# A change to a kernel

A Trainium2 kernel in Tile. Each change is traced through the code before it is run; then its result is given, and at the end why.

## The inputs

From the reference program:

~~~python
D_MODEL = 1024
BATCH = 1
SEQ = 256
DEPTH = 2
CTX_LEN = 256
GRID_W = 64
N_HEADS = 16
HEAD_DIM = D_MODEL // N_HEADS
D_FF = 2816
N_MIXERS = 2
NA_KH_MAX = 8
NA_KW = 16
NA_QC = 16
NA_KBW = 2 * NA_KW
CONV_W = 3
ROPE_BASE = 10000.0
N_MOD = 9
N_NA_LAYERS = (DEPTH + N_MIXERS - 1) // N_MIXERS
N_CONV_LAYERS = DEPTH // N_MIXERS
DN_ALPHA = (2.0 * DEPTH) ** 0.25
DN_BETA = (8.0 * DEPTH) ** -0.25
LN_EPS = 1e-6
kernel_name = "hybrid_natten_shortconv_deepnorm_dit"
_drawn_inputs = setup_inputs
def setup_inputs(seed: int = 0) -> dict:
    key = jax.random.key(seed)
    ks = jax.random.split(key, 16)
    D, F = D_MODEL, D_FF
    def nrm(k, shape, s):
        return jax.random.normal(k, shape, jnp.float32) * s
    return {
        "x": nrm(ks[0], (BATCH, SEQ, D), 1.0),
        "c": nrm(ks[1], (BATCH, D), 1.0),
        "ctx": nrm(ks[2], (BATCH, CTX_LEN, D), 1.0),
        "c_ctx": nrm(ks[3], (D,), 1.0),
        "ada_w": nrm(ks[4], (DEPTH, D, N_MOD * D), 0.5 * D ** -0.5),
        "ada_b": nrm(ks[5], (DEPTH, N_MOD * D), 0.02),
        "ln_g": 1.0 + nrm(ks[6], (DEPTH, 3, D), 0.02),
        "ln_b": nrm(ks[7], (DEPTH, 3, D), 0.02),
        "ffn_w_in": nrm(ks[8], (DEPTH, 2, D, 2 * F), D ** -0.5),
        "ffn_w_out": nrm(ks[9], (DEPTH, 2, F, D), DN_BETA * F ** -0.5),
        "na_w_qkv": nrm(ks[10], (N_NA_LAYERS, D, 3 * D), D ** -0.5),
        "na_w_out": nrm(ks[11], (N_NA_LAYERS, D, D), DN_BETA * D ** -0.5),
        "na_rpb": nrm(ks[12], (N_NA_LAYERS, N_HEADS, 2 * NA_KH_MAX - 1, 2 * NA_KW - 1), 0.1),
        "sc_w_in": nrm(ks[13], (N_CONV_LAYERS, D, 3 * D), D ** -0.5),
        "sc_conv": nrm(ks[14], (N_CONV_LAYERS, CONV_W, D), CONV_W ** -0.5),
        "sc_w_out": nrm(ks[15], (N_CONV_LAYERS, D, D), DN_BETA * D ** -0.5),
    }
def setup_inputs(seed=0):
    import zlib
    import numpy as np
    out = dict(_drawn_inputs(seed))
    spreads = {}
    factors = {'ctx': 200.0, 'ada_b': 4.438, 'na_rpb': 64.0, 'c_ctx': 8.0}
    for name, (base, spread) in spreads.items():
        noise = np.random.default_rng([zlib.crc32(name.encode()), seed]).standard_normal(out[name].shape)
        drawn = base * np.exp(spread * noise) if base else spread * noise
        out[name] = jnp.asarray(drawn.astype(out[name].dtype))
    for name, factor in factors.items():
        out[name] = (out[name] * factor).astype(out[name].dtype)
    return out
~~~

## The kernel

This version passes the check below.

~~~python
from contextlib import ExitStack
from itertools import islice
import concourse.bass as bass
import concourse.tile as tile
from concourse import mybir
from concourse.masks import make_identity
from concourse._compat import with_exitstack
F32 = mybir.dt.float32
F32R = mybir.dt.float32r
AF = mybir.ActivationFunctionType
ALU = mybir.AluOpType
AX = mybir.AxisListType
PSUM = bass.MemoryType.PSUM
P = 128
D = 1024
FF = 2816
KC = D // P
NH = 16
HD = 64
ALPHA = float((2.0 * 2) ** 0.25)
EPS = 1e-6
NP = FF // 256
UK = 2
KU = KC // UK
UN = UK * 512
NACT = 38
S2 = 7
WB = (4, 5, 5)
PB = {"mm": 3, "at": 3, "tp": 2}
W_EARLY = 40
ADA_LATE = 20
LN_EARLY = 60
LEAD = 5
TAIL = 3
XAT = 1
A_LAG = 2
A_PRE = 2
NX_AT = 2
R0 = 2.4
R1 = 2.9
R2 = 1.9
R3 = 1.0
LN_LAG = (5, 5)
LT_LAG = (5, 5)
F0_LAG = (5, 5, 6, 7)
G_LAG = 4
ROPE_EARLY = 70
S_EARLY = 40
V_LAG = 1
AHEAD = 3
P_EARLY = 70
V_EARLY = 70
W_HI = 2
W_LO = 2
NA = (1, 2, 1, 0, 0, 0)
NB = (2, 2, 1, 0, 0, 0)
E0 = (0,)
E2 = (0, 5, 7)
@with_exitstack
def backbone_kernel(
    ctx: ExitStack,
    tc: tile.TileContext,
    x, c, ctxt, c_ctx, ada_w, ada_b, ln_g, ln_b,
    ffn_w_in, ffn_w_out, na_w_qkv, na_w_out, na_rpb_rev,
    sc_w_in, sc_conv, sc_w_out, rope_tab, win_mask, out,
):
    nc = tc.nc
    sync = nc.sync
    cp = ctx.enter_context(tc.tile_pool(name="cp", bufs=1))
    wp = ctx.enter_context(tc.tile_pool(name="wp", bufs=3))
    ap = ctx.enter_context(tc.tile_pool(name="ap", bufs=NACT))
    sp = ctx.enter_context(tc.tile_pool(name="sp", bufs=2))
    pp = ctx.enter_context(tc.tile_pool(name="pp", bufs=4, space=PSUM))
    ctx.enter_context(tc.manual_schedule(engines={mybir.EngineType.PE}))
    phase = tc.tile_pool(name="ph0", bufs=1)
    hp = phase.__enter__()
    uid = [0]
    w_early = [0]
    ext = [1, 0]
    ada_late = [0]
    def nm(s):
        uid[0] += 1
        return f"{s}_{uid[0]}"
    def act(dt=F32, s="a"):
        return ap.tile([P, 512], dt, tag="act", name=nm(s))
    def bank(tag, s):
        return pp.tile([P, 512], F32, tag=tag, bufs=PB[tag], name=nm(s))
    def mmb(s="mm", t=0):
        return bank("at" if t % 2 else "mm", s)
    def tpb(s="tp"):
        return bank("tp", s)
    def split(src, hi, lo):
        nc.scalar.activation(hi, src, AF.Copy)
        nc.vector.tensor_tensor(out=lo, in0=src, in1=hi.bitcast(F32), op=ALU.subtract)
    clock = [0]
    waiting = []
    background = [None, 0.0, 0.0]
    class Late:
        def __init__(self, n, fn):
            self.due, self.fn, self.val, self.done = clock[0] + n, fn, None, False
            waiting.append(self)
        def get(self):
            if not self.done:
                self.done = True
                waiting.remove(self)
                self.val = self.fn()
            return self.val
    def settle():
        while waiting:
            waiting[0].get()
    def bg_step():
        with tc.high_priority(offset=-ada_late[0]):
            if next(background[0], 0) == 0:
                background[0] = None
    def tick(n=1):
        clock[0] += n
        for w in [w for w in waiting if w.due <= clock[0]]:
            w.get()
        background[2] += background[1] * n
        while background[0] is not None and background[2] >= 1:
            background[2] -= 1
            bg_step()
    def set_background(gen, rate):
        background[:] = [gen, rate, 0.0]
    def drain():
        while background[0] is not None:
            bg_step()
    def mmu(ps, ops, first, last):
        n = len(ops)
        for i, (lh, ll, rh, rl) in enumerate(ops):
            nc.tensor.matmul(ps, lh, rh, start=first and i == 0, stop=False)
            nc.tensor.matmul(ps, lh, rl, start=False, stop=False)
        for i, (lh, ll, rh, rl) in enumerate(ops):
            nc.tensor.matmul(ps, ll, rh, start=False, stop=last and i == n - 1)
    def wunit(srcs, kn, s):
        raw = wp.tile([P, UN], F32, tag="wr", bufs=WB[0], name=nm(s + "r"))
        ext[1] += 1
        if ext[0] and ext[1] % (5 + ext[0]) in (E0 if ext[0] == 1 else E2):
            hi = hp.tile([P, UN], F32R, tag="whx", bufs=ext[0], name=nm(s + "h"))
            lo = hp.tile([P, UN], F32R, tag="wlx", bufs=ext[0], name=nm(s + "l"))
        else:
            hi = wp.tile([P, UN], F32R, tag="wh", bufs=WB[1], name=nm(s + "h"))
            lo = wp.tile([P, UN], F32R, tag="wl", bufs=WB[2], name=nm(s + "l"))
        rv, hv, lv = (t[:, :kn * 512].rearrange("p (a b) -> p a b", a=kn) for t in (raw, hi, lo))
        with tc.high_priority(offset=w_early[0]):
            for src, c in srcs:
                sync.dma_start(rv[:, :, c:c + src.shape[2]], src)
            m = kn * 512
            for a in range(0, m, m // W_HI):
                nc.scalar.activation(hi[:, a:a + m // W_HI], raw[:, a:a + m // W_HI], AF.Copy)
            for a in range(0, m, m // W_LO):
                b = a + m // W_LO
                nc.vector.tensor_tensor(out=lo[:, a:b], in0=raw[:, a:b], in1=hi[:, a:b].bitcast(F32), op=ALU.subtract)
        return hv, lv
    def wrows(w, r0, n, c0, s):
        src = w[r0:r0 + n * P, c0:c0 + 512].rearrange("(k p) n -> p k n", p=P)
        return wunit([(src, 0)], n, s)
    def wpair(w, u, c0, c1, s):
        if c1 == c0 + 256:
            return wrows(w, u * UK * P, UK, c0, s)
        src = w[u * UK * P:(u + 1) * UK * P, :].rearrange("(k p) n -> p k n", p=P)
        return wunit([(src[:, :, c0:c0 + 256], 0), (src[:, :, c1:c1 + 256], 256)], UK, s)
    ident = cp.tile([P, P], F32, tag="ident", name="ident")
    make_identity(nc, ident)
    lnc = cp.tile([P, 2], F32, tag="lnc", name="lnc")
    nc.gpsimd.memset(lnc[:, 0:1], EPS)
    nc.gpsimd.memset(lnc[:, 1:2], -0.5)
    cst = cp.tile([P, KC, 32], F32, tag="cst", name="cst")
    nc.vector.memset(cst, 0.0)
    warm = cp.tile([1, 1], F32, tag="warm", name="warm")
    nc.gpsimd.memset(warm, 0.0)
    nc.scalar.activation(warm, warm, AF.Silu)
    crow = cp.tile([16, P], F32, tag="crow", name="crow")
    sync.dma_start(crow[0:8], c[0].rearrange("(a b) -> a b", b=P))
    sync.dma_start(crow[8:16], c_ctx.rearrange("(a b) -> a b", b=P))
    pt = tpb("ctp")
    nc.tensor.transpose(pt[:, 0:16], crow, ident[0:16, 0:16])
    nc.scalar.activation(cst[:, :, 0:2], pt[:, 0:16].rearrange("p (v k) -> p k v", v=2), AF.Silu)
    ones = cp.tile([P, 32], F32, tag="ones", name="ones")
    nc.vector.memset(ones, 1.0)
    sel = cp.tile([P, 4], F32, tag="sel", name="sel")
    idv = ident.rearrange("p (o m e) -> p o m e", o=2, m=2)
    sv = sel.rearrange("p (m v) -> p m v", m=2)
    nc.vector.tensor_tensor(out=sv, in0=idv[:, 0, :, 0:2], in1=idv[:, 1, :, 0:2], op=ALU.add)
    nc.vector.tensor_tensor(out=sv, in0=sv, in1=idv[:, 0, :, 2:3].to_broadcast([P, 2, 2]), op=ALU.add)
    win_sb = cp.tile([P, 64], F32, tag="wmask", name="wmask")
    rope = cp.tile([P, 2, 4, HD], F32, tag="rope", name="rope")
    scr = [tc.dram_tile([2, 9 * D], F32, name=f"scr{i}") for i in range(2)]
    xscr = tc.dram_tile([2 * P, D], F32, name="xscr")
    bias_rows = []
    def ada(vecs):
        acc = {}
        for l, m in dict.fromkeys((l, m) for l, m, _ in vecs):
            for k in range(KC):
                w = hp.tile([P, D], F32, tag="ar", bufs=3, name=nm("ar"))
                sync.dma_start(w, ada_w[l, k * P:(k + 1) * P, m * D:(m + 1) * D])
                for i, vec in enumerate(vecs):
                    if vec[:2] != (l, m):
                        continue
                    if k == 0:
                        a = hp.tile([P, D], F32, tag="acc", bufs=2, name=nm("acc"))
                        acc[i] = [a[:, 0:512], a[:, 512:D]]
                    sc = cst[:, k, vec[2]:vec[2] + 1]
                    for h in range(2):
                        src, a = w[:, h * 512:(h + 1) * 512], acc[i][h]
                        if k == 0:
                            nc.vector.tensor_scalar(a, src, sc, None, op0=ALU.mult)
                        else:
                            nc.vector.scalar_tensor_tensor(out=a, in0=src, scalar=sc, in1=a,
                                                           op0=ALU.mult, op1=ALU.add)
                yield 1
        n = 2 * len(vecs)
        if not bias_rows:
            bias_rows.append(hp.tile([P, 512], F32, tag="adab", name=nm("adab")))
            nc.gpsimd.memset(bias_rows[0], 0.0)
        bt = bias_rows[0]
        for i, (l, m, v) in enumerate(vecs):
            sync.dma_start(bt[64 * i:64 * i + 64:32], ada_b[l, m * D:(m + 1) * D].rearrange("(a b) -> a b", b=512))
        yield 1
        yield 1
        yield 1
        rows = hp.tile([P, 512], F32, tag="adar", name=nm("adar"))
        ps = tpb("ada")
        for i in range(len(vecs)):
            for h in range(2):
                j = 2 * i + h
                nc.tensor.matmul(ps[32 * j:32 * j + 32, :], ones, acc[i][h], start=True, stop=True)
        nc.vector.tensor_tensor(out=rows[:32 * n], in0=ps[:32 * n], in1=bt[:32 * n], op=ALU.add)
        for i, (l, m, v) in enumerate(vecs):
            sync.dma_start(scr[l][v, m * D:(m + 1) * D].rearrange("(a b) -> a b", b=512),
                           rows[64 * i:64 * i + 64:32, :])
        yield 1
    def stream(*groups):
        for g in groups:
            yield from ada(g)
    def row_bc(src, half, s, pool=None):
        t = pool(s) if pool else act(F32, s)
        sync.dma_start(t, bass.AP(src.tensor, src.offset + half * 512, [[0, P], [1, 512]]))
        return t
    def mod_rows(l, m, s):
        return [row_bc(scr[l][0, m * D:(m + 1) * D], h, s) for h in range(2)]
    def ln_rows(l, i, pool=None):
        return ([row_bc(ln_g[l, i], h, "lng", pool) for h in range(2)],
                [row_bc(ln_b[l, i], h, "lnb", pool) for h in range(2)])
    def fold_cols(l, v, m, ln):
        r = sp.tile([32, P], F32, tag="mrow", bufs=2, name=nm("mrow"))
        for i, src in enumerate((scr[l][v, (m + 1) * D:(m + 2) * D], scr[l][v, m * D:(m + 1) * D],
                                 ln_g[ln[0], ln[1]], ln_b[ln[0], ln[1]])):
            sync.dma_start(r[8 * i:8 * i + 8], src.rearrange("(a b) -> a b", b=P))
        def rest():
            ps = tpb("mcT")
            nc.tensor.transpose(ps[:, 0:32], r, ident[0:32, 0:32])
            c = sp.tile([P, 6, KC], F32, tag="gcol", bufs=2, name=nm("gcol"))
            nc.vector.tensor_copy(c[:, 0:4].rearrange("p a b -> p (a b)"), ps[:, 0:32])
            nc.vector.scalar_tensor_tensor(out=c[:, 4], in0=c[:, 0], scalar=1.0, in1=c[:, 2], op0=ALU.add, op1=ALU.mult)
            nc.vector.scalar_tensor_tensor(out=c[:, 5], in0=c[:, 0], scalar=1.0, in1=c[:, 3], op0=ALU.add, op1=ALU.mult)
            nc.vector.tensor_tensor(out=c[:, 5], in0=c[:, 5], in1=c[:, 1], op=ALU.add)
            return c[:, 4], c[:, 5]
        return Late(6, rest)
    def residual(ps, xt, gate, wgt, alpha, stats=None):
        t = sp.tile([P, 512], F32, tag="tmp", bufs=3, name=nm("res"))[:, 0:ps.shape[1]]
        nc.vector.scalar_tensor_tensor(out=t, in0=ps, scalar=wgt, in1=gate, op0=ALU.mult, op1=ALU.mult)
        if alpha is None:
            nc.vector.tensor_tensor(out=xt, in0=xt, in1=t, op=ALU.add)
        else:
            nc.vector.scalar_tensor_tensor(out=xt, in0=xt, scalar=alpha, in1=t, op0=ALU.mult, op1=ALU.add)
        if stats is not None:
            nc.vector.bn_stats(stats, xt)
    def stat_tile(n=2):
        return sp.tile([P, 3, 6], F32, tag="stats", bufs=6, name=nm("st"))[:, 0:n]
    def finish_stats(st):
        mv = sp.tile([P, 2], F32, tag="mv", bufs=6, name=nm("mv"))
        nc.vector.bn_aggr(mv, st)
        rs = sp.tile([P, 1], F32, tag="rs", bufs=6, name=nm("rs"))
        nc.gpsimd.tensor_tensor(out=rs, in0=mv[:, 1:2], in1=lnc[:, 0:1], op=ALU.add)
        nc.gpsimd.tensor_tensor(out=rs, in0=rs, in1=lnc[:, 1:2], op=ALU.pow)
        return mv, rs
    def modulated(z, mv, rs, GB, lag):
        for h in range(2):
            nc.vector.tensor_scalar(z[h], z[h], mv[:, 0:1], rs, op0=ALU.subtract, op1=ALU.mult)
        def rest():
            G, B = GB.get()
            res = []
            for h in range(2):
                ps = tpb("hT")
                for k in range(4):
                    nc.tensor.transpose(ps[:, k * P:(k + 1) * P], z[h][:, k * P:(k + 1) * P], ident)
                t = sp.tile([P, 512], F32, tag="s2", bufs=S2, name=nm("h"))
                with tc.high_priority(offset=LN_EARLY):
                    hi, lo = act(F32R, "hTh"), act(F32R, "hTl")
                    for k in range(4):
                        s, c = slice(k * P, (k + 1) * P), slice(4 * h + k, 4 * h + k + 1)
                        nc.scalar.activation(t[:, s], ps[:, s], AF.Identity, bias=B[:, c], scale=G[:, c])
                    split(t, hi, lo)
                res.append((hi, lo))
            return res
        return Late(lag, rest)
    def hsl(hT, k):
        hi, lo = hT.get()[k // 4]
        s = (k % 4) * P
        return hi[:, s:s + P], lo[:, s:s + P]
    def lead_in(np):
        r = range(KU)
        o = [(0, 0, u) for u in r] + [(0, 1, u) for u in r[:2]] + [(1, 0, u) for u in r] + [(1, 1, u) for u in r[:2]]
        o += [(t, 1, u) for u in r[2:] for t in range(2)]
        return o + [(t, p, u) for p in range(2, np) for u in r for t in range(2)]
    def panels(cols, w, hTs, order, done, s):
        units, banks = {}, {}
        for t, p, u in order:
            if (p, u) not in units:
                units[p, u] = wpair(w, u, *cols[p], s)
            if (t, p) not in banks:
                banks[t, p] = mmb(s, t)
            hi, lo = units[p, u]
            mmu(banks[t, p], [(*hsl(hTs[t], UK * u + i), hi[:, i], lo[:, i]) for i in range(UK)], u == 0, u == KU - 1)
            if u == KU - 1:
                done(p, t, banks.pop((t, p)))
            yield
            tick()
    def run(gen):
        for _ in gen:
            pass
    def gated(func, finish, s):
        part, res = {}, []
        def done(p, t, bk):
            g = sp.tile([P, 256], F32, tag="s2", bufs=S2, name=nm("sil"))
            nc.scalar.activation(g, bk[:, 0:256], func)
            nc.vector.tensor_tensor(out=g, in0=g, in1=bk[:, 256:512], op=ALU.mult)
            part[p, t] = g
            if t == 1:
                def rest():
                    ps = tpb(s)
                    for i in range(2):
                        g = part.pop((p, i))
                        for j in range(2):
                            nc.tensor.transpose(ps[:, j * 256 + i * P:j * 256 + (i + 1) * P], g[:, j * P:(j + 1) * P], ident)
                    return finish(p, ps)
                res.append(Late(G_LAG, rest))
        return done, res
    def order_skew(nu):
        u = [(n, i) for n in range(2) for i in range(nu)]
        o = []
        for i in range(len(u) + LEAD):
            if i < len(u):
                o.append((0, *u[i]))
            if i >= LEAD:
                o.append((1, *u[i - LEAD]))
        return o
    def order_last(nu):
        return order_skew(nu)[:-TAIL] + [(1, 1, u, c, c + 256) for c in (0, 256) for u in range(nu - TAIL, nu)]
    def order_late(nu):
        e = nu - 1
        banks = ((0, 0), (0, 1), (1, 0))
        o = [(t, n, u) for t, n in banks for u in range(e - 1)]
        o += [(t, n, u) for u in (e - 1, e) for t, n in banks]
        return o + [(1, 1, u) for u in range(nu)]
    def out_gemm(w, lhs, nk, order, evac, s, wrow0=0):
        nu = -(-nk // UK)
        units, banks = {}, {}
        ends = {(t, n, *c): u for t, n, u, *c in order}
        for t, n, u, *c in order:
            b = (t, n, *c)
            k0, kn = u * UK, min(UK, nk - u * UK)
            if (n, u) not in units:
                units[n, u] = wrows(w, wrow0 + k0 * P, kn, n * 512, s)
            first = b not in banks
            if first:
                banks[b] = mmb(s, t)
            hi, lo = units[n, u]
            cs = slice(*(c or (0, 512)))
            ps = banks[b][:, cs]
            mmu(ps, [(*lhs(k0 + i, t), hi[:, i, cs], lo[:, i, cs]) for i in range(kn)], first, u == ends[b])
            if u == ends[b]:
                with tc.high_priority(offset=LN_EARLY):
                    evac(t, n, ps, *c)
            yield
            tick()
    w_in, w_out = ffn_w_in[0, 0], ffn_w_out[0, 0]
    ab0 = hp.tile([P, D], F32, tag="acc", bufs=2, name="ab0")
    nc.vector.memset(ab0, 0.0)
    sync.dma_start(ab0[2:64:32], ada_b[0, 0:2 * D].rearrange("(m b) -> m b", m=2))
    xt = []
    for t in range(4):
        if t < 2:
            xt.append([act(F32, "x") for _ in range(2)])
        else:
            big = hp.tile([P, 2, 512], F32, tag="pt", bufs=4, name=nm("xc"))
            xt.append([big[:, 0], big[:, 1]])
    mcol = cp.tile([P, KC, 2, 2], F32, tag="mcol", name="mcol")
    hT0 = []
    nar = [0]
    def start_tile():
        nar[0] += 1
        if nar[0] % 5 in (2, 4):
            return hp.tile([P, 2, 512], F32, tag="pt", bufs=4, name=nm("ar")).rearrange("p a b -> p (a b)")
        return hp.tile([P, D], F32, tag="ar", bufs=3, name=nm("ar"))
    def start_step(k0, n):
        ps = tpb("ada")
        m = n * P
        kt = 512 // m
        last = KC // kt - 1
        for a in range(KC // kt):
            w = start_tile().rearrange("p (k m c) -> p k m c", k=kt, m=2)
            for i in range(2):
                sync.dma_start(w[:, :, i], bass.AP(ada_w.tensor, ada_w.offset + a * kt * P * 9 * D + i * D + k0 * P,
                                                   [[9 * D, P], [P * 9 * D, kt], [1, m]]))
            if a == (last if k0 else XAT) and k0 % 2 == 0:
                for t in range(4):
                    src = x[0] if t < 2 else ctxt[0]
                    sync.dma_start(xt[t][k0 // 4][:, k0 % 4 * P:k0 % 4 * P + 256],
                                   src[(t % 2) * P:(t % 2 + 1) * P, k0 * P:k0 * P + 256])
            for i in range(kt):
                for j in range(2):
                    o = 64 * (i % 2) + 32 * j
                    nc.tensor.matmul(ps[o:o + 32, 0:m], cst[:, a * kt + i, :], w[:, i, j, :],
                                     start=(a == 0 and i < 2), stop=(a == last and i >= kt - 2))
            if (a + 1) % (n if n == 1 else 2) == 0:
                yield
        rows = sp.tile([P, 256], F32, tag="s2", bufs=S2, name=nm("rows"))
        nc.vector.tensor_tensor(out=rows[:, 0:m], in0=ps[:, 0:m], in1=ab0[:, k0 * P:k0 * P + m], op=ALU.add)
        def xT(k):
            px = tpb("xT")
            for t in range(4):
                nc.tensor.transpose(px[:, t * P:(t + 1) * P], xt[t][k // 4][:, (k % 4) * P:(k % 4 + 1) * P], ident)
            return px
        def mod(k, px):
            t = sp.tile([P, 512], F32, tag="s2", bufs=S2, name=nm("h"))
            hi, lo = act(F32R, "h0h"), act(F32R, "h0l")
            with tc.high_priority(offset=W_EARLY):
                for v in range(2):
                    s = slice(v * 256, (v + 1) * 256)
                    nc.scalar.activation(hi[:, s], px[:, s], AF.Identity, bias=mcol[:, k, 0, v:v + 1],
                                         scale=mcol[:, k, 1, v:v + 1])
                for v in range(2):
                    s = slice(v * 256, (v + 1) * 256)
                    nc.vector.tensor_scalar(t[:, s], px[:, s], mcol[:, k, 1, v:v + 1], mcol[:, k, 0, v:v + 1],
                                            op0=ALU.mult, op1=ALU.add)
                nc.vector.tensor_tensor(out=lo, in0=t, in1=hi.bitcast(F32), op=ALU.subtract)
            hT0.append((hi, lo))
        px = xT(k0)
        yield
        pc = tpb("mc")
        for i in range(n):
            nc.tensor.matmul(pc[:, 4 * i:4 * i + 4], rows[:, i * P:(i + 1) * P], sel, start=True, stop=True)
        pv = pc[:, 0:4 * n].rearrange("p (k m v) -> p k m v", k=n, m=2)
        nc.vector.tensor_copy(mcol[:, k0:k0 + n, 0, :], pv[:, :, 0, :])
        nc.vector.tensor_scalar(mcol[:, k0:k0 + n, 1, :], pv[:, :, 1, :], 1.0, None, op0=ALU.add)
        mod(k0, px)
        yield
        if n > 1:
            mod(k0 + 1, xT(k0 + 1))
            yield
    def f0_mm(ps, units, j, z, ks):
        s = slice(z * 256 + j * P, z * 256 + (j + 1) * P)
        for k in ks:
            hi, lo = units[k // UK]
            lh, ll = hi[:, k % UK, s], lo[:, k % UK, s]
            nc.tensor.matmul(ps, lh, hT0[k][0], start=(k == 0), stop=False)
            nc.tensor.matmul(ps, ll, hT0[k][0], start=False, stop=False)
            nc.tensor.matmul(ps, lh, hT0[k][1], start=False, stop=(k == KC - 1))
    def f0_gate(bk):
        t = sp.tile([P, 512], F32, tag="s2", bufs=S2, name=nm("sil0"))
        nc.scalar.activation(t, bk[0], AF.Silu)
        nc.vector.tensor_tensor(out=t, in0=t, in1=bk[1], op=ALU.mult)
        hi, lo = act(F32R, "gh"), act(F32R, "gl")
        split(t, hi, lo)
        return hi, lo
    def w1(p, us=range(KU)):
        return [wpair(w_in, u, p * 256, FF + p * 256, "w1") for u in us]
    u0, u1 = [], []
    b0 = [[mmb("f0", z) for z in range(2)] for _ in range(2)]
    b1 = [mmb("f0", z) for z in range(2)]
    steps = ((0, 1), (1, 1), (2, 2), (4, 2), (6, 2))
    run(start_step(*steps[0]))
    for q, (k0, n) in enumerate(steps):
        nxt = start_step(*steps[q + 1]) if q < 4 else iter(())
        for g in range(6):
            if g == 0 and k0 % 2 == 0:
                u0 += w1(0, [k0 // 2])
            for _ in range((NA if q == 0 else NB)[g]):
                next(nxt, 0)
            if g == 0 and k0 % 2 == 0:
                u1 += w1(1, [k0 // 2])
            p, j, z = g // 4, g // 2 % 2, g % 2
            f0_mm((b0[j], b1)[p][z], (u0, u1)[p], j, z, range(k0, k0 + n))
        run(nxt)
    sync.dma_start(win_sb, win_mask)
    sync.dma_start(rope, rope_tab.rearrange("(t p) a b -> p t a b", p=P))
    w_early[0] = W_EARLY
    set_background(stream([(0, 2, 0), (0, 2, 1)], [(0, 3, 0), (0, 3, 1)], [(0, 4, 0), (0, 4, 1)],
                          [(0, 5, 0), (0, 6, 0)], [(0, 7, 0), (0, 8, 0)], [(1, 0, 0)]), 0.45)
    ada_late[0] = 0
    stats, gates, hTs = {}, [], {}
    GB = None
    parts = ((0, 4), (4, 8), (8, NP))
    for fh, (p0, p1) in enumerate(parts):
        gT = []
        for p in range(p0, p1):
            units = u0 if p == 0 else u1 if p == 1 else w1(p)
            for j in range(2):
                if p == 0:
                    bk = b0[j]
                elif p == 1 and j == 0:
                    bk = b1
                else:
                    bk = []
                    for z in range(2):
                        bk.append(mmb("f0", z))
                        for k in range(0, KC, 2):
                            f0_mm(bk[z], units, j, z, (k, k + 1))
                            tick()
                gT.append(f0_gate(bk))
        if fh == 0:
            for v in range(2):
                big = hp.tile([P, 2, 512], F32, tag="pt", bufs=4, name=nm("gate"))
                sync.dma_start(big.rearrange("p a b -> p (a b)"),
                               bass.AP(scr[0].tensor, scr[0][v, 2 * D:3 * D].offset, [[0, P], [1, D]]))
                gates.append([big[:, 0], big[:, 1]])
            background[1] = 0.4
            ada_late[0] = ADA_LATE
        def evac(t, n, bank, fh=fh):
            if fh < 2:
                residual(bank, xt[t][n], gates[t // 2][n], 0.5, None if fh else ALPHA)
                return
            if n == 0:
                stats[t] = stat_tile()
            residual(bank, xt[t][n], gates[t // 2][n], 0.5, None, stats[t][:, n])
            if n == 1:
                mv, rs = finish_stats(stats[t])
                hTs[t] = modulated(xt[t], mv, rs, GB[t // 2], F0_LAG[t])
        if fh == 2:
            drain()
            GB = [fold_cols(0, v, 3, (0, 0)) for v in range(2)]
        nk = 2 * (p1 - p0)
        order = [(t, n, u) for n in range(2) for t in range(4) for u in range(nk // UK)]
        run(out_gemm(w_out, lambda k, t: (gT[k][0][:, t * P:(t + 1) * P], gT[k][1][:, t * P:(t + 1) * P]),
                     nk, order, evac, "w2", wrow0=p0 * 256))
    def s2t(s):
        return sp.tile([P, 512], F32, tag="s2", bufs=S2, name=nm(s))
    def new_x(l, i, pool=None):
        lnr = ln_rows(l, i, pool)
        for t in range(2):
            for h in range(2):
                nc.vector.tensor_tensor(out=xt[t][h], in0=xt[t][h], in1=lnr[0][h], op=ALU.mult)
                nc.vector.tensor_tensor(out=xt[t][h], in0=xt[t][h], in1=lnr[1][h], op=ALU.add)
    def sub_end(w, lhs, nk, l, i, gm, wgt, nxt, s, order):
        gate = mod_rows(l, gm, "gate")
        lnr = None if nxt else ln_rows(l, i)
        GB = fold_cols(nxt[0], 0, nxt[1], (l, i)) if nxt else None
        st, hTs = {}, [None, None]
        def evac(t, n, bank, *c):
            if n == 0:
                st[t] = stat_tile(2 if nxt or t == 0 else 3)
            part = nxt is None and t == n == 1
            cs = slice(*(c or (0, 512)))
            residual(bank, xt[t][n][:, cs], gate[n][:, cs], wgt, None if c else ALPHA,
                     None if part and not c else st[t][:, n + (c[0] // 256 if c else 0)])
            if n == 1 and (not part or c and c[1] == 512):
                mv, rs = finish_stats(st[t])
                if nxt:
                    hTs[t] = modulated(xt[t], mv, rs, GB, (LN_LAG if nk > KC else LT_LAG)[t])
                else:
                    for h in range(2):
                        nc.vector.scalar_tensor_tensor(out=xt[t][h], in0=xt[t][h], scalar=mv[:, 0:1], in1=lnr[0][h],
                                                       op0=ALU.subtract, op1=ALU.mult)
                    for h in range(2):
                        nc.vector.scalar_tensor_tensor(out=xt[t][h], in0=xt[t][h], scalar=rs, in1=lnr[1][h],
                                                       op0=ALU.mult, op1=ALU.add)
                        sync.dma_start(out[0, t * P:(t + 1) * P, h * 512:(h + 1) * 512], xt[t][h])
        return out_gemm(w, lhs, nk, order, evac, s), hTs, (lambda: new_x(l, i))
    def lhs_T(tl):
        def f(k, t):
            s = (k % 2) * 256 + t * P
            g = tl[k // 2]
            hi, lo = g.get() if isinstance(g, Late) else g
            return hi[:, s:s + P], lo[:, s:s + P]
        return f
    def ffn(hTs, later, l, j, i, gm, nxt):
        def finish(p, ps):
            hi, lo = act(F32R, "gh"), act(F32R, "gl")
            split(ps, hi, lo)
            return hi, lo
        done, gT = gated(AF.Silu, finish, "gT")
        def done2(p, t, bk):
            done(p, t, bk)
            if p == 1 and t == 1:
                later()
        run(panels([(p * 256, FF + p * 256) for p in range(NP)], ffn_w_in[l, j], hTs, lead_in(NP), done2, "w1"))
        drain()
        g, hTs, later = sub_end(ffn_w_out[l, j], lhs_T(gT), 2 * NP, l, i, gm, 0.5, nxt, "w2",
                                order_skew(NP) if nxt else order_last(NP))
        run(g)
        return hTs, later
    def rtile(n):
        if n == 256:
            return hp.tile([P, n], F32, tag="kr", bufs=8, name=nm("kr"))
        return sp.tile([P, n], F32, tag="s2", bufs=S2, name=nm("qr"))
    def roped(src, t, which, nh):
        n = nh * HD
        C = rope[:, t, 2 * which, :]
        S = rope[:, t, 2 * which + 1, :].rearrange("p (a b e) -> p a b e", a=2, b=2)
        r1 = rtile(n)
        r2 = sp.tile([P, n], F32, tag="tmp", bufs=3, name=nm("r2"))
        nc.vector.tensor_tensor(out=r1.rearrange("p (h d) -> p h d", h=nh), in0=src.rearrange("p (h d) -> p h d", h=nh),
                                in1=C.unsqueeze(1).to_broadcast([P, nh, HD]), op=ALU.mult)
        bv = src.rearrange("p (h a b e) -> p h a b e", h=nh, a=2, b=2)
        rv = r2.rearrange("p (h a b e) -> p h a b e", h=nh, a=2, b=2)
        for b in range(2):
            nc.vector.tensor_tensor(out=rv[:, :, :, b, :], in0=bv[:, :, :, 1 - b, :],
                                    in1=S[:, :, b, :].unsqueeze(1).to_broadcast([P, nh, 2, 16]), op=ALU.mult)
        nc.vector.tensor_tensor(out=r1, in0=r1, in1=r2, op=ALU.add)
        return r1
    BIAS = {}
    def bias_pair(h, qt):
        for hh in (h, h + 1):
            bt = hp.tile([P, 4, 64], F32, tag="bias", bufs=4, name=nm("bias"))
            for i in range(2):
                bias_dma[:] = [sync.dma_start(bt[64 * i:64 * i + 64],
                                              bass.AP(na_rpb_rev.tensor,
                                                      na_rpb_rev.offset + hh * 465 + (7 - 2 * qt - i) * 31 - 48,
                                                      [[1, 64], [31, 4], [1, 64]]))]
            nc.gpsimd.tensor_tensor(out=bt, in0=bt, in1=win_sb[:, ::-1].unsqueeze(1).to_broadcast([P, 4, 64]),
                                    op=ALU.add)
            BIAS[hh, qt] = bt[:, :, ::-1]
    w_qkv = na_w_qkv[0]
    def tile_panel(c0, c1, hl, s, each):
        units = []
        for t, hT in enumerate(hl):
            bk = mmb(s)
            for u in range(KU):
                if t == 0:
                    units.append(wpair(w_qkv, u, c0, c1, s))
                hi, lo = units[u]
                mmu(bk, [(*hsl(hT, UK * u + i), hi[:, i], lo[:, i]) for i in range(UK)], u == 0, u == KU - 1)
                if u == KU - 1:
                    with tc.high_priority(offset=ROPE_EARLY):
                        each(t, bk)
                yield
                tick()
    def kv_quarter(g, res):
        krs, v = [], []
        def each(t, bk):
            if t < 2:
                krs.append(roped(bk[:, 0:256], t, 1, 4))
            else:
                r1 = rtile(256)
                nc.scalar.activation(r1, bk[:, 0:256], AF.Copy)
                krs.append(r1)
            v.append(act(F32R, "v"))
            z = v[t].rearrange("p (h s d) -> p h s d", h=4, s=2)
            split(bk[:, 256:512].rearrange("p (h d) -> p h d", h=4), z[:, :, 0], z[:, :, 1])
        yield from tile_panel(D + g * 256, 2 * D + g * 256, [hTs[t] for t in range(4)], "wkv", each)
        def rest():
            kT = []
            for j in range(2):
                ps = tpb("kT")
                for t in range(4):
                    nc.tensor.transpose(ps[:, t * P:(t + 1) * P], krs[t][:, j * P:(j + 1) * P], ident)
                hi, lo = act(F32R, "kTh"), act(F32R, "kTl")
                split(ps, hi, lo)
                kT.append((hi, lo))
            return kT
        res.append((Late(1, rest), v))
    def q_half(g, res):
        qrs = []
        yield from tile_panel(g * 512, g * 512 + 256, [hTs[0], hTs[1]], "wq", lambda t, bk: qrs.append(roped(bk, t, 0, 8)))
        def rest():
            qT = []
            for j in range(2):
                ps = tpb("qT")
                for i in range(2):
                    for t in range(2):
                        nc.tensor.transpose(ps[:, i * 256 + t * P:i * 256 + (t + 1) * P],
                                            qrs[t][:, (2 * j + i) * P:(2 * j + i + 1) * P], ident)
                hi, lo = act(F32R, "qTh"), act(F32R, "qTl")
                split(ps, hi, lo)
                qT.append((hi, lo))
            return qT
        res.append(Late(2, rest))
    oT = []
    bias_dma = []
    KV, Q = [], []
    def scores(h, qt):
        ch = h % 8 // 2
        qh, ql = Q[h // 8].get()[ch // 2]
        qs = slice((ch % 2) * 256 + qt * P, (ch % 2) * 256 + (qt + 1) * P)
        kh, kl = KV[h // 4][0].get()[(h % 4) // 2]
        banks = [bank("at", "S") for _ in range(2)]
        for f in range(3):
            for i in range(2):
                ps = slice(64 * i, 64 * i + 64)
                nc.tensor.matmul(banks[i], (qh, qh, ql)[f][ps, qs], (kh, kl, kh)[f][ps, :], start=f == 0, stop=f == 2)
        res = []
        for i, S in enumerate(banks):
            Sv = S[:, 0:256].rearrange("p (a b) -> p a b", a=4)
            nc.vector.tensor_tensor(out=Sv, in0=Sv, in1=BIAS.pop((h + i, qt)), op=ALU.add)
            mx = hp.tile([P, 3], F32, tag="mx", bufs=6, name=nm("mx"))
            nc.vector.tensor_reduce(out=mx[:, 0:1], in_=S, axis=AX.X, op=ALU.max, negate=True)
            pr = hp.tile([P, 512], F32, tag="pr", bufs=4, name=nm("pr"))
            nc.scalar.activation(pr, S, AF.Exp, bias=mx[:, 0:1], accum_out=mx[:, 1:2])
            nc.vector.reciprocal(mx[:, 2:3], mx[:, 1:2])
            nc.scalar.activation(pr, pr, AF.Copy, scale=mx[:, 2:3])
            res.append(pr)
        return res
    PT = {}
    def probs_T(h, qt, pr):
        if h not in PT:
            PT[h] = [hp.tile([P, 4, 256], F32R, tag="pt", bufs=4, name=nm("pT")) for _ in range(2)]
        pth, ptl = PT[h]
        pt = tpb("PT")
        for k in range(4):
            nc.tensor.transpose(pt[:, k * P:(k + 1) * P], pr[:, k * P:(k + 1) * P], ident)
        split(pt.rearrange("p (k q) -> p k q", k=4), pth[:, :, qt * P:(qt + 1) * P], ptl[:, :, qt * P:(qt + 1) * P])
    osum = {}
    def values(h):
        pth, ptl = PT.pop(h)
        ps = mmb("o")[:, 0:256]
        s = slice(h % 4 * P, (h % 4 + 1) * P)
        v = KV[h // 4][1]
        for k in range(4):
            nc.tensor.matmul(ps, v[k][:, s], pth[:, k], start=k == 0, stop=False)
            nc.tensor.matmul(ps, v[k][:, s], ptl[:, k], start=False, stop=k == 3)
        if h % 2 == 0:
            osum[0] = sp.tile([P, 512], F32, tag="tmp", bufs=3, name=nm("osum"))[:, 0:256]
        p0 = h % 2 * 64
        t = osum[0][p0:p0 + 64]
        nc.scalar.activation(t, ps[64:128], AF.Copy)
        nc.vector.tensor_tensor(out=t, in0=ps[0:64], in1=t, op=ALU.add)
        if h % 2:
            if len(oT) <= h // 4:
                oT.append([hp.tile([P, 512], F32R, tag="oT", bufs=6, name=nm("oT")) if len(oT) < 3 else act(F32R, "oT")
                           for _ in range(2)])
            cs = slice((h // 2 % 2) * 256, (h // 2 % 2) * 256 + 256)
            split(osum[0], *(z[:, cs] for z in oT[h // 4]))
    phase.__exit__(None, None, None)
    ext[0] = 0
    phase = tc.tile_pool(name="ph1", bufs=1)
    hp = phase.__enter__()
    bias_pair(0, 0)
    run(q_half(0, Q))
    run(kv_quarter(0, KV))
    def filler():
        yield from kv_quarter(1, KV)
        yield from kv_quarter(2, KV)
        yield from q_half(1, Q)
        yield from kv_quarter(3, KV)
    def last_filler():
        with tc.issue_after(bias_dma[-1].ins):
            for t in range(2):
                for h in range(2):
                    xt[t][h] = act(F32, "x")
                    sync.dma_start(xt[t][h], xscr[t * P:(t + 1) * P, h * 512:(h + 1) * 512])
            gen, nh, lt = sub_end(na_w_out[0], lhs_T(oT), KC, 0, 1, 5, 1.0, (0, 6), "wo", order_late(KU))
        box.extend([nh, lt])
        yield from gen
    box = []
    fill = filler()
    rate = [R0] * 8 + [R1] * 8 + [R2] * 8 + [R3] * 12
    credit = 0.0
    steps = [(h + i, qt) for h in range(0, NH, 2) for qt in range(2) for i in range(2)]
    prs = {}
    LAG = A_LAG
    fin = None
    def fill_some(n):
        for _ in range(n):
            if next(fill, 0) == 0:
                break
    fill_some(A_PRE)
    for i in range(len(steps) + LAG + V_LAG):
        if i == NX_AT:
            new_x(0, 0, s2t)
            for t in range(2):
                for h in range(2):
                    sync.dma_start(xscr[t * P:(t + 1) * P, h * 512:(h + 1) * 512], xt[t][h])
        while i + AHEAD < len(steps) and len(KV) <= steps[i + AHEAD][0] // 4:
            fill_some(1)
        if i < len(steps) and i % 2 == 0:
            with tc.high_priority(offset=S_EARLY):
                prs[i], prs[i + 1] = scores(*steps[i])
            if i % 2 == 0 and i + 2 < len(steps):
                bias_pair(*steps[i + 2])
        credit += rate[min(i, len(rate) - 1)]
        n = int(credit)
        credit -= n
        if i >= 24 and fin is None:
            run(fill)
            fin = last_filler()
            fill = islice(fin, 9)
        fill_some((n + 1) // 2)
        if 0 <= i - LAG < len(steps):
            with tc.high_priority(offset=P_EARLY):
                probs_T(*steps[i - LAG], prs.pop(i - LAG))
        fill_some(n // 2)
        j = i - LAG - V_LAG
        if j >= 0 and steps[j][1] == 1:
            with tc.high_priority(offset=V_EARLY):
                values(steps[j][0])
    run(fill)
    run(fin)
    phase.__exit__(None, None, None)
    hTs, later = box
    phase = tc.tile_pool(name="ph2", bufs=1)
    hp = phase.__enter__()
    bias_rows.clear()
    ext[0] = 3
    set_background(stream([(1, 1, 0), (1, 2, 0)], [(1, 3, 0)]), 0.35)
    hTs, later = ffn(hTs, later, 0, 1, 2, 8, (1, 0))
    set_background(stream([(1, 4, 0), (1, 5, 0)], [(1, 6, 0)]), 0.35)
    hTs, later = ffn(hTs, later, 1, 0, 0, 2, (1, 3))
    set_background(stream([(1, 7, 0)]), 0.4)
    srow = cp.tile([24, P], F32, tag="srow", name="srow")
    sync.dma_start(srow, sc_conv[0].rearrange("j (k p) -> (j k) p", p=P))
    taps = cp.tile([P, 3, KC], F32, tag="taps", name="taps")
    def taps_rest():
        ps = tpb("scT")
        nc.tensor.transpose(ps[:, 0:24], srow, ident[0:24, 0:24])
        nc.vector.tensor_copy(taps.rearrange("p j k -> p (j k)"), ps[:, 0:24])
    taps_late = Late(8, taps_rest)
    w = sc_w_in[0]
    bT = [None] * 4
    bs = {}
    def conv(n, ps):
        taps_late.get()
        y = sp.tile([P, 512], F32, tag="s2", bufs=S2, name=nm("y"))
        for j in range(2):
            k = 2 * n + j
            u = ps[:, j * 256:(j + 1) * 256]
            yj = y[:, j * 256:(j + 1) * 256]
            nc.vector.tensor_scalar(yj, u, taps[:, 1, k:k + 1], None, op0=ALU.mult)
            nc.vector.scalar_tensor_tensor(out=yj[:, 1:256], in0=u[:, 0:255], scalar=taps[:, 0, k:k + 1],
                                           in1=yj[:, 1:256], op0=ALU.mult, op1=ALU.add)
            nc.vector.scalar_tensor_tensor(out=yj[:, 0:255], in0=u[:, 1:256], scalar=taps[:, 2, k:k + 1],
                                           in1=yj[:, 0:255], op0=ALU.mult, op1=ALU.add)
        nc.vector.tensor_tensor(out=y, in0=y, in1=bT[n].get(), op=ALU.mult)
        hi, lo = act(F32R, "yh"), act(F32R, "yl")
        split(y, hi, lo)
        return hi, lo
    cdone, yT = gated(AF.Copy, lambda p, ps: conv(p - 2, ps), "uT")
    def done(p, t, bk):
        if p >= 2:
            return cdone(p, t, bk)
        b = sp.tile([P, 512], F32, tag="s2", bufs=S2, name=nm("bs"))
        nc.scalar.activation(b, bk, AF.Copy)
        bs[p, t] = b
        if t == 1:
            for j in range(2):
                def rest(j=j):
                    ps = tpb("bT")
                    for i in range(2):
                        for t in range(2):
                            nc.tensor.transpose(ps[:, i * 256 + t * P:i * 256 + (t + 1) * P],
                                                bs[p, t][:, (2 * j + i) * P:(2 * j + i + 1) * P], ident)
                    b = act(F32, "bT")
                    nc.scalar.activation(b, ps, AF.Copy)
                    return b
                bT[2 * p + j] = Late(G_LAG, rest)
            if p == 1:
                later()
    cols = [(0, 256), (512, 768)] + [(D + n * 256, 2 * D + n * 256) for n in range(4)]
    run(panels(cols, w, hTs, lead_in(6), done, "wc"))
    drain()
    set_background(stream([(1, 8, 0)]), 0.35)
    g, hTs, later = sub_end(sc_w_out[0], lhs_T(yT), KC, 1, 1, 5, 1.0, (1, 6), "wo", order_late(KU))
    run(g)
    ffn(hTs, later, 1, 1, 2, 8, None)
    settle()
    phase.__exit__(None, None, None)
_INS = ["x", "c", "ctx", "c_ctx", "ada_w", "ada_b", "ln_g", "ln_b", "ffn_w_in", "ffn_w_out",
        "na_w_qkv", "na_w_out", "na_rpb", "sc_w_in", "sc_conv", "sc_w_out"]
def _shape_constants():
    import numpy as np
    t = np.arange(256)
    inv = 10000.0 ** (-np.arange(16) / 16)
    ar = (t // 64)[:, None] * inv[None]
    ac = (t % 64)[:, None] * inv[None]
    cos = np.stack([np.cos(ar), np.cos(ac)], 1).astype(np.float32)
    sin = np.stack([np.sin(ar), np.sin(ac)], 1).astype(np.float32)
    C = np.stack([cos, cos], 2).reshape(256, 64)
    S = np.stack([-sin, sin], 2).reshape(256, 64)
    q = np.float32(0.125)
    rope = np.stack([C * q, S * q, C, S], 1).astype(np.float32)
    qc = np.arange(64)
    w0 = np.clip(qc - 8, 0, 48)
    ok = (qc[None] >= w0[:, None]) & (qc[None] < w0[:, None] + 16)
    m = np.where(ok, 0.0, -1e30).astype(np.float32)
    return rope, np.concatenate([m, m], 0)
def kernel(**inputs):
    import numpy as np
    import concourse.bacc as bacc
    from concourse.bass_utils import run_bass_kernel_spmd
    nc = bacc.Bacc("TRN2", target_bir_lowering=False, num_devices=1)
    arrays, args = {}, []
    def add(name, a):
        a = np.ascontiguousarray(a)
        arrays[f"in_{name}_dram"] = a
        args.append(nc.dram_tensor(f"in_{name}_dram", a.shape, mybir.dt.from_np(a.dtype), kind="ExternalInput").ap())
    for name in _INS:
        a = np.asarray(inputs[name])
        if name == "na_rpb":
            a = a[0, :, :, ::-1]
        add(name, a)
    rope, mask = _shape_constants()
    add("rope", rope)
    add("mask", mask)
    args.append(nc.dram_tensor("out_0_dram", (1, 256, D), F32, kind="ExternalOutput").ap())
    with tile.TileContext(nc) as tc:
        backbone_kernel(tc, *args)
    r = run_bass_kernel_spmd(nc, [arrays], core_ids=[0])
    return r.results[0]["out_0_dram"]
~~~

## The check

Each version is built for the chip and then run in the instruction-level simulator with its race detector on. The run must end, and the outputs must be finite and agree with the reference within bounds. A version can fail by a data race, a semaphore race, a deadlock, NaN or inf, wrong values, a read of memory that it has not written, or a refusal by the build. The simulator fills memory that was never written with NaN and refuses most reads of bytes that still belong to an earlier tile. Tile gives a tile its slot at its first write; tiles of one tag take their slots in the order in which the code first writes them, while other ready work may be reordered; a deadlock over slots is found when the kernel is built. The race detector takes semaphore waits and drains, with what follows from them, as order. Queue order serves between TensorE's matmuls and transposes, except in the row-tile case below; on another engine it does not order a compute instruction's write after an earlier compute instruction's read, whatever the distance. It also counts as data races, when nothing orders them, two engines on one PSUM bank and 32-partition quadrant, reads included; two matmuls from different row tiles of one tiling mode into one bank and quadrant; and two Pool instructions in which different Q7 cores both read or both write the same 16 partitions, the cores being counted from each operand's start partition. A wait on an engine's compute instruction covers its earlier compute instructions. Most reads of SBUF or PSUM bytes last written under another tensor's name are refused, padding included.

## Change 1, to the kernel above

~~~diff
--- before.py
+++ after.py
@@ -170,7 +170,7 @@
     warm = cp.tile([1, 1], F32, tag="warm", name="warm")
     nc.gpsimd.memset(warm, 0.0)
     nc.scalar.activation(warm, warm, AF.Silu)
-    crow = cp.tile([16, P], F32, tag="crow", name="crow")
+    crow = sp.tile([32, P], F32, tag="mrow", bufs=2, name="crow")[0:16]
     sync.dma_start(crow[0:8], c[0].rearrange("(a b) -> a b", b=P))
     sync.dma_start(crow[8:16], c_ctx.rearrange("(a b) -> a b", b=P))
     pt = tpb("ctp")
@@ -611,9 +611,16 @@
         nc.vector.tensor_tensor(out=r1, in0=r1, in1=r2, op=ALU.add)
         return r1
     BIAS = {}
+    bz = []
+    def back(t):
+        return t.rearrange("p (a b) -> p a b", b=64)[:, :, ::-1]
     def bias_pair(h, qt):
+        if not bz:
+            bz.append(hp.tile([P, 5, 4, 64], F32, tag="bias", name="bias"))
+            nc.gpsimd.memset(bz[0][:, 2], 0.0)
         for hh in (h, h + 1):
-            bt = hp.tile([P, 4, 64], F32, tag="bias", bufs=4, name=nm("bias"))
+            n = 3 * qt + hh % 2
+            bt = bz[0][:, n]
             for i in range(2):
                 bias_dma[:] = [sync.dma_start(bt[64 * i:64 * i + 64],
                                               bass.AP(na_rpb_rev.tensor,
@@ -621,7 +628,7 @@
                                                       [[1, 64], [31, 4], [1, 64]]))]
             nc.gpsimd.tensor_tensor(out=bt, in0=bt, in1=win_sb[:, ::-1].unsqueeze(1).to_broadcast([P, 4, 64]),
                                     op=ALU.add)
-            BIAS[hh, qt] = bt[:, :, ::-1]
+            BIAS[hh, qt] = bass.AP(bz[0].tensor, bt.offset, [bt.ap[0], [(2 - n) * 256, 2], [1, 256]])
     w_qkv = na_w_qkv[0]
     def tile_panel(c0, c1, hl, s, each):
         units = []
@@ -657,7 +664,7 @@
                 for t in range(4):
                     nc.tensor.transpose(ps[:, t * P:(t + 1) * P], krs[t][:, j * P:(j + 1) * P], ident)
                 hi, lo = act(F32R, "kTh"), act(F32R, "kTl")
-                split(ps, hi, lo)
+                split(ps.rearrange("p (a b) -> p a b", b=64), back(hi), back(lo))
                 kT.append((hi, lo))
             return kT
         res.append((Late(1, rest), v))
@@ -691,18 +698,20 @@
                 ps = slice(64 * i, 64 * i + 64)
                 nc.tensor.matmul(banks[i], (qh, qh, ql)[f][ps, qs], (kh, kl, kh)[f][ps, :], start=f == 0, stop=f == 2)
         res = []
+        mx = hp.tile([P, 6], F32, tag="mx", bufs=6, name=nm("mx"))
         for i, S in enumerate(banks):
-            Sv = S[:, 0:256].rearrange("p (a b) -> p a b", a=4)
-            nc.vector.tensor_tensor(out=Sv, in0=Sv, in1=BIAS.pop((h + i, qt)), op=ALU.add)
-            mx = hp.tile([P, 3], F32, tag="mx", bufs=6, name=nm("mx"))
-            nc.vector.tensor_reduce(out=mx[:, 0:1], in_=S, axis=AX.X, op=ALU.max, negate=True)
+            Sv = S.rearrange("p (c n) -> p c n", c=2)
+            nc.vector.tensor_tensor_reduce(out=Sv, in0=Sv, in1=BIAS.pop((h + i, qt)), scale=-1.0, scalar=3.0e38,
+                                           op0=ALU.add, op1=ALU.min, accum_out=mx[:, i:i + 1])
             pr = hp.tile([P, 512], F32, tag="pr", bufs=4, name=nm("pr"))
-            nc.scalar.activation(pr, S, AF.Exp, bias=mx[:, 0:1], accum_out=mx[:, 1:2])
-            nc.vector.reciprocal(mx[:, 2:3], mx[:, 1:2])
-            nc.scalar.activation(pr, pr, AF.Copy, scale=mx[:, 2:3])
+            nc.scalar.activation(back(pr), S.rearrange("p (a b) -> p a b", b=64), AF.Exp, bias=mx[:, i:i + 1], scale=-1.0,
+                                 accum_out=mx[:, 2 + i:3 + i])
             res.append(pr)
+        nc.vector.reciprocal(mx[:, 4:6], mx[:, 2:4])
+        RS[h, qt] = mx[:, 4:6]
         return res
     PT = {}
+    RS = {}
     def probs_T(h, qt, pr):
         if h not in PT:
             PT[h] = [hp.tile([P, 4, 256], F32R, tag="pt", bufs=4, name=nm("pT")) for _ in range(2)]
@@ -714,7 +723,12 @@
     osum = {}
     def values(h):
         pth, ptl = PT.pop(h)
-        ps = mmb("o")[:, 0:256]
+        bk = mmb("o")
+        ps = bk[:, 0:256]
+        if h % 2:
+            for qt in range(2):
+                nc.tensor.transpose(bk[:, 256 + qt * P:256 + (qt + 1) * P],
+                                    RS.pop((h - 1, qt)).unsqueeze(2).to_broadcast([P, 2, 64]), ident)
         s = slice(h % 4 * P, (h % 4 + 1) * P)
         v = KV[h // 4][1]
         for k in range(4):
@@ -731,6 +745,7 @@
                 oT.append([hp.tile([P, 512], F32R, tag="oT", bufs=6, name=nm("oT")) if len(oT) < 3 else act(F32R, "oT")
                            for _ in range(2)])
             cs = slice((h // 2 % 2) * 256, (h // 2 % 2) * 256 + 256)
+            nc.vector.tensor_tensor(out=osum[0], in0=osum[0], in1=bk[:, 256:512], op=ALU.mult)
             split(osum[0], *(z[:, cs] for z in oT[h // 4]))
     phase.__exit__(None, None, None)
     ext[0] = 0
@@ -808,7 +823,7 @@
     set_background(stream([(1, 4, 0), (1, 5, 0)], [(1, 6, 0)]), 0.35)
     hTs, later = ffn(hTs, later, 1, 0, 0, 2, (1, 3))
     set_background(stream([(1, 7, 0)]), 0.4)
-    srow = cp.tile([24, P], F32, tag="srow", name="srow")
+    srow = sp.tile([32, P], F32, tag="mrow", bufs=2, name="srow")[0:24]
     sync.dma_start(srow, sc_conv[0].rearrange("j (k p) -> (j k) p", p=P))
     taps = cp.tile([P, 3, KC], F32, tag="taps", name="taps")
     def taps_rest():
~~~

### Trace

**Step 1. The hunks.**
- `crow` moves from pool `cp` to pool `sp`, tag `mrow`, as the first 16 rows of a [32, 128] tile.
- `bias_pair`: four rotating bias tiles become one tile [P, 5, 4, 64]. Entry 2 is zeroed, the bias goes to entry `3 * qt + hh % 2`, and a hand-built AP is stored.
- `kv_quarter`: kT hi and lo are written reversed within 64-column blocks.
- `scores`: add and max become one `tensor_tensor_reduce` with a negated result. Exp uses scale -1 and a reversed output. One `mx` [P, 6] serves a pair, and normalisation is removed.
- `values`: two transposes of the reciprocals go into columns 256:512 of the output bank, and `osum` is multiplied by them.
- `srow` also moves to tag `mrow`.

**Step 2. Do `crow` and `srow` fit the `mrow` rotation?** The tag has `bufs=2`, and every tile on it is [32, 128] fp32, 512 bytes per partition. `crow` is written first by DMAs to rows 0:8 and 8:16. The transpose reads exactly those 16 rows with `ident[0:16, 0:16]`, so no row 16..31 is read. The next two tiles on the tag are the `fold_cols(0, v, 3, ...)` pair, which take slot 1 and then slot 0. The `crow` transpose is among the first PE instructions, so its release precedes them.

`srow` follows the fold tile of `sub_end(..., nxt=(1, 3))`. That fold's `Late(6, rest)` falls due six ticks into a GEMM of far more steps, so its transpose is already in the PE order. The `srow` transpose is in `Late(8)`, before the next `fold_cols` in the `sc_w_out` `sub_end`. Its DMA covers all 24 rows read. No cycle arises.

**Step 3. Space.** In `ph1` the bias goes from 4 × 1024 = 4096 bytes to 5 × 1024 = 5120, the pool default being `bufs=1`. `cp` loses 512 + 512 = 1024 bytes. `mx` grows from 12 to 24 bytes in each of six buffers; with padding to 32 bytes that adds nothing. The net change in `ph1` is zero, and `ph0` and `ph2` gain room.

**Step 4. Does the hand-built bias AP name the right bytes?** Entries are 256 elements long. For qt=0, n is 0 or 1, with steps +512 and +256: both reach entry 2. For qt=1, n is 3 or 4, with steps -256 and -512: again entry 2. The partition entry is `bt.ap[0]`, the tile's own row step, and later dims stay inside the 1280-element row, as the SBUF page of the Trainium skill requires. The shape [P, 2, 256] matches `Sv`. Entry 2 is zeroed by `nc.gpsimd.memset(bz[0][:, 2], 0.0)` before any use; entry n is filled by two DMAs of 64 rows and then masked on Pool. The AP keeps `bz[0].tensor`, the form the code also uses for `scr`, so the dependency stays attached to the tile.

**Step 5. Can a bias entry be overwritten early?** The trace order is `bias_pair(0,0)` on entries 0 and 1, `scores(0,0)`, `bias_pair(0,1)` on 3 and 4, `scores(0,1)`, then `bias_pair(2,0)` on 0 and 1. The readers of (0,0) are traced before that last write, so the write-after-read is recorded. A middle trip, i=16, runs `scores(8,0)` and then loads (8,1) into 3 and 4, last read by `scores(6,1)` at i=14. At i=62, `i + 2 < len(steps)` stops the loading. The reuse distance equals that of the old four buffers, so the DMA queue gains no longer wait. The Pool memset and adds all start at partition 0, so the same core serves the same partitions.

**Step 6. Is the key reversal consistent?** `back` turns each 64-column block around. `split(ps.rearrange(...), back(hi), back(lo))` writes hi reversed, and lo subtracts the same reversed view of hi, so the pairs agree. All 512 columns of hi and lo are covered. Scores therefore appear with keys reversed in each block. The stored bias was previously read through `::-1`, so unreversed storage order now matches the reversed keys. Context columns add zeros. Exp reads S in blocks and writes `back(pr)`, so `pr` returns to natural key order before `probs_T`; V is untouched.

**Step 7. Is the softmax algebra right?** With op0 add, scale -1 and op1 min from 3.0e38, Sv = -(S + b), and the accumulator is min(-(S + b)) = -max(S + b). Masked entries become about +1e30, below the 3.0e38 seed. Exp evaluates -1·Sv + (-max) = S + b - max. The row sum goes to `mx[:, 2 + i]`, and the reciprocal reads columns 2:4 after both are written. One tensor input is in PSUM and the other in SBUF, which the PSUM page permits; the fp32 write to PSUM is legal. The Trainium skill does not describe the builder for `tensor_tensor_reduce`, so its scale order is taken from the argument names: a residual risk.

**Step 8. Does `mx` live long enough?** For pair p, scores come at i=4p and 4p+2. `values(h+1)` has j=4p+3, so i=4p+6. By then `scores` has also allocated at 4p+4 and 4p+6: four tiles alive of six. No slot wait can close on itself. The last pair, p=15 by heads (14, 15), starts at i=28·2/2+... which is miscounted: 16 heads give eight pairs, so p runs 0..7. The last pops come at i=34, inside `len(steps) + 3` with 32 steps.

**Step 9. A correction to step 5.** With 32 steps the last score call is at i=30, and the guard stops loading there, not at 62. The entry alternation is unchanged, so the conclusion stands.

**Step 10. The reciprocal transposes.** `RS.pop((h - 1, qt))` uses the even head, the key under which `scores` stored it. The input [P, 2, 64] has 128 columns: 64 copies of head h-1, then 64 of head h. Transposed, rows 0:64 hold the reciprocals of h-1 and rows 64:128 those of h, with queries along columns `256 + qt * P`. `osum` has the same rows and 256 query columns. The data is fp32, like `ident`.

**Step 11. Bank bits.** Do the transposes and the value group disturb each other in `bk`? The transposes complete as issued, before the group. The group's `start=k == 0` clears the bank's bits but not its data, as the PSUM page states, and nothing accumulates into 256:512 later. The DVE multiply has one PSUM input. ACT and DVE accesses to this bank are serialised within the tensor by Tile's bank tracking. For even h, columns 256:512 are neither written nor read.

**Step 12. Removed work.** Dropping the Copy normalisation leaves `pr` at most 1, and hi and lo still sum to it. The linear rescale after the value product is equal up to rounding. The multiply precedes `split(osum[0], ...)` in trace order on the same tile, so split waits for it.

**Step 13. Weighing.** No certain fault emerges. The riskiest new access is the hand-built bias AP with its negative steps, closed by `[(2 - n) * 256, 2]` and the memset of entry 2. Remaining doubt lies in a builder refusal of the three-dimensional broadcast transpose input or of the reduce form. The forecast is a pass.

Verdict before the run: it passes the check (chance of passing: 77 in 100).

### Result

The version was refused by the build.

~~~text
AssertionError: matmul: the stationary operand (lhsT) lowers to [[6, 128], [1, 2], [0, 64]], which must be a [K, M] pattern with exactly one free dimension (got 3 dims including the partition dim); slice or rearrange lhsT so its free dims merge (the compiler back end: "RHS AP can only have one free dimension")
  line 922, in kernel: backbone_kernel(tc, *args)
  line 812, in backbone_kernel: values(steps[j][0])
  line 730, in values: nc.tensor.transpose(bk[:, 256 + qt * P:256 + (qt + 1) * P],
~~~

## Trying a fix

Step 13 left a builder refusal of the broadcast transpose input open, and that is the fault: lhsT lowers to [[6, 128], [1, 2], [0, 64]], two free dimensions that cannot merge, because a step of 1 over 2 does not continue a step of 0 over 64. One transpose per head leaves a single free dimension.

~~~diff
--- before.py
+++ after.py
@@ -728,6 +728,8 @@
         if h % 2:
             for qt in range(2):
-                nc.tensor.transpose(bk[:, 256 + qt * P:256 + (qt + 1) * P],
-                                    RS.pop((h - 1, qt)).unsqueeze(2).to_broadcast([P, 2, 64]), ident)
+                rs = RS.pop((h - 1, qt))
+                for i in range(2):
+                    nc.tensor.transpose(bk[64 * i:64 * i + 64, 256 + qt * P:256 + (qt + 1) * P],
+                                        rs[:, i:i + 1].to_broadcast([P, 64]), ident)
         s = slice(h % 4 * P, (h % 4 + 1) * P)
         v = KV[h // 4][1]
~~~

Each stationary operand becomes [[6, 128], [0, 64]], one free dimension. The outputs start at partitions 0 and 64 and together fill the same 128 rows and 256 columns that the multiply reads. They are column tiles in different quadrants, with all 128 rows contracted, so no row tiles meet. No tile or byte of space is added. The remaining risks are a refusal of the zero step and a later fault in the reduce form or its values, which the build error hid. Chance of passing: 76 in 100.

The patched version was refused by the build.

~~~text
DOES NOT COMPILE: (Matmult: I-4147)Source Kernel "kernel:"File "kernel.py",line 732 [INTERNAL_ERROR] [NCC_IBIR151] PSUM partition on transpose matrix multiplication outputs must be 0, got partition 64 instead!
[cut]
~~~

### A second try, on top of the first

The first fault is gone: the kernel traces through, and the stationary message is not repeated. The first patch fell short, since it met a second rule. The back end refuses a transpose whose PSUM output starts at a partition other than 0, and got 64: that is i=1 of the patched loop, whose output is `bk[64 * i:64 * i + 64, ...]`; i=0 starts at 0. The stack below the message is cut. The rule is worded for transpose outputs; the kernel's plain matmuls in `ada` write `ps[32 * j:32 * j + 32, :]`, up to partition 96. A repair that keeps the output split by rows must fill rows 64:128 without transpose mode. A plain fp32 matmul with the broadcast column as stationary and `ident` as moving gives out[m, q] = reciprocal of query q, the same block. This keeps the one-dimensional stationary operand and needs no staging tile. No other transpose in the kernel writes away from partition 0.

~~~diff
--- before.py
+++ after.py
@@ -730,6 +730,6 @@
                 rs = RS.pop((h - 1, qt))
                 for i in range(2):
-                    nc.tensor.transpose(bk[64 * i:64 * i + 64, 256 + qt * P:256 + (qt + 1) * P],
-                                        rs[:, i:i + 1].to_broadcast([P, 64]), ident)
+                    nc.tensor.matmul(bk[64 * i:64 * i + 64, 256 + qt * P:256 + (qt + 1) * P],
+                                     rs[:, i:i + 1].to_broadcast([P, 64]), ident, start=True, stop=True)
         s = slice(h % 4 * P, (h % 4 + 1) * P)
         v = KV[h // 4][1]
~~~

Plain matmuls at column offsets already occur in `ada`, so partition 64 should be accepted. Each of the four is a closed group: a later start clears bits, not data, and the value group adds nothing to columns 256:512. The reciprocals are finite, so the products with the zeros of `ident` add nothing. Remaining risks are the zero step at code generation, fp32 rounding of the product, and the reduce form's scale order, which no run has reached yet. Chance of passing: 77 in 100.

The patched version passed the check.

The run confirms the plain fp32 matmuls with the zero-step column, and the values for these inputs; it was not run on a chip. The patch cures both refusals, adds no ordering and keeps the change, giving up transpose mode for this block. In the last forecast "column offsets" must be read as column tiles, that is, start partitions of the output: `ps[32 * j:32 * j + 32, :]` offsets partitions and takes all columns. No run tested the `crow` and `srow` hunks alone.

## Why change 1 failed

The rule that a stationary operand has exactly one free dimension comes from the build's message. As the TensorE page of the Trainium skill gives it, a transpose computes `in.T @ identity`, so its input is that operand. Two free dims with counts above 1 merge only if the outer step equals the inner step times the inner count, here 1 against 0 × 64 = 0.

Before the change the reciprocals never reached TensorE: `nc.scalar.activation(pr, pr, AF.Copy, scale=mx[:, 2:3])` applied them per partition on ScalarE.

The second refusal came with the first patch, which split the output by rows. Its rule is also the message's: a transpose writes from PSUM partition 0. A plain matmul is not under it.

On a chip. The build refuses this version, so no program exists and nothing reaches a chip.

The trace in hindsight. Step 10 went wrong. It reads "The input [P, 2, 64] has 128 columns: 64 copies of head h-1, then 64 of head h", checks values, rows and dtype, and moves on. It assumed that 128 elements in the right order make a legal operand, without forming the step and count pairs. Step 13 did list "a builder refusal of the three-dimensional broadcast transpose input" as remaining doubt, but no step had worked it through, and the forecast stayed a pass. The `i=62` of step 5 was a miscount that step 9 put right, and step 8 corrected its own count of the pairs; neither bears on the refusal.

The other transpose inputs printed, such as `pr[:, k * P:(k + 1) * P]` or `krs[t][:, j * P:(j + 1) * P]`, have one free run; this was the only broadcast view handed to TensorE as stationary. That contrast was a cue, not the rule. A like cue preceded the second refusal: the printed transposes write from partition 0, and only plain matmuls, as in `ada`, write elsewhere.

The doubt in step 7 about `tensor_tensor_reduce` did not come true: the same call stands in the patched version, which passes.

To carry over. When a change feeds a broadcast or rearranged view to a TensorE transpose or as `lhsT`, write its step and count pairs and check that the free dims merge into one; a step-0 inner dim under a nonzero outer step does not, where both counts are above 1. When splitting a transpose to get there, keep each output at PSUM partition 0, or use a plain matmul with the identity.
